# A change to a kernel

A Trainium2 kernel in raw Bass. Each change is traced through the code before it is run; then its result is given, and at the end why.

## The inputs

From the reference program:

~~~python
D_MODEL = 1024
BATCH = 1
SEQ = 256
DEPTH = 2
CTX_LEN = 256
GRID_W = 64
N_EVEN = (DEPTH + 1) // 2
N_ODD = DEPTH // 2
EPS = 1e-6
MLA_HEADS = 8
QK_NOPE = 64
QK_ROPE = 32
QK_HEAD = QK_NOPE + QK_ROPE
V_HEAD = 64
Q_LORA = 256
KV_LORA = 128
MLA_WIDTH = MLA_HEADS * V_HEAD
ROPE_BASE = 10000.0
ATTN_BLOCK = 128
S5_WIDTH = 512
S5_GROUP = 16
S5_GROUPS = S5_WIDTH // S5_GROUP
S5_STATE = 64
S5_MIN_STEP = 1e-3
S5_MAX_STEP = 1e-1
EVEN_IN = Q_LORA + KV_LORA + QK_ROPE + S5_WIDTH
EVEN_OUT = MLA_WIDTH + S5_WIDTH
HY_WIDTH = D_MODEL
FILT_EMB = 33
FILT_BANDS = (FILT_EMB - 1) // 2
FILT_HIDDEN = 64
SHORT_CONV = 3
HY_MIN_DECAY = -math.log(1e-2) / 1.5
HY_MAX_DECAY = -math.log(1e-2) / 0.3
N_EXPERTS = 64
TOP_K = 6
EXPERT_FF = 256
SHARED_FF = 256
ROUTE_SCALE = 2.5
MOE_BLOCK = 256
kernel_name = 'hybrid_mla_s5_hyena_moe_prefix_dit'
~~~

The reference program's inputs, by name, type and shape:

~~~text
x: float32 [1, 256, 1024]
c: float32 [1, 1024]
ctx: float32 [1, 256, 1024]
c_ctx: float32 [1024]
ada_w: float32 [2, 1024, 6144]
ada_b: float32 [2, 6144]
ev_w_in: float32 [1, 1024, 928]
mla_q_norm: float32 [1, 256]
mla_w_uq: float32 [1, 256, 768]
mla_kv_norm: float32 [1, 128]
mla_w_ukv: float32 [1, 128, 1024]
mla_q_qknorm: float32 [1, 96]
mla_k_qknorm: float32 [1, 96]
s5_lam_re: float32 [1, 2, 32, 64]
s5_lam_im: float32 [1, 2, 32, 64]
s5_log_step: float32 [1, 2, 32]
s5_b_re: float32 [1, 2, 32, 64, 16]
s5_b_im: float32 [1, 2, 32, 64, 16]
s5_c_re: float32 [1, 2, 32, 16, 64]
s5_c_im: float32 [1, 2, 32, 16, 64]
s5_d: float32 [1, 512]
s5_glu_w: float32 [1, 512, 512]
s5_glu_b: float32 [1, 512]
ev_w_out: float32 [1, 1024, 1024]
hy_w_in: float32 [1, 1024, 3072]
hy_conv_w: float32 [1, 3, 3072]
hy_conv_b: float32 [1, 3072]
hy_f_w1: float32 [1, 33, 64]
hy_f_b1: float32 [1, 64]
hy_f_w2: float32 [1, 64, 64]
hy_f_b2: float32 [1, 64]
hy_f_w3: float32 [1, 64, 2048]
hy_f_freq: float32 [1, 64]
hy_bias: float32 [1, 1024]
hy_w_out: float32 [1, 1024, 1024]
moe_router_w: float32 [2, 1024, 64]
moe_router_b: float32 [2, 64]
moe_w_gate: float32 [2, 64, 1024, 256]
moe_w_up: float32 [2, 64, 1024, 256]
moe_w_down: float32 [2, 64, 256, 1024]
moe_sh_gate: float32 [2, 1024, 256]
moe_sh_up: float32 [2, 1024, 256]
moe_sh_down: float32 [2, 256, 1024]
~~~

## The kernel

This version passes the check below. Parts that the changes do not touch are left out, as marked.

~~~python
import math
from contextlib import ExitStack
import numpy as np
import concourse.bass as bass
from concourse import mybir
F32 = mybir.dt.float32
U32 = mybir.dt.uint32
BF16 = mybir.dt.bfloat16
ALU = mybir.AluOpType
ACT = mybir.ActivationFunctionType
AX = mybir.AxisListType
P = 128
D = 1024
KD = D // P
L = 256
# ... lines 16 to 28 left out
NE, TOPK, FF = 64, 6, 256
# ... lines 30 to 33 left out
S, HALF = 64, 32
STATIC = 4
# ... lines 36 to 42 left out
FIRST, GROUP = 4, 12
SECOND, FILL_AT, LATER = 9, 11, 16
# ... lines 45 to 50 left out
GU, HT, DN, ACC = 0, 1, 2, 4
OV_SEL, OV_INDEX, OV_TURNED, OV_HIDDEN, OV_HIDDEN_TURNED, OV_ROWS, OVD = 2, 8, 10, 11, 12, 13, 13
OVP = 6
RPT = TOPK
WEXP = KD * FF * 2 + (FF // P) * D
ADC = 512
NADC = 2 * 6 * D // ADC
# ... lines 58 to 63 left out
    out, at = {}, 0
# ... lines 65 to 74 left out
MCST, NMCST = offsets((("tri", P), ("iota", S), ("iota_more", L - S), ("tok", 2), ("row", 2), ("beyond", 1)))
# ... lines 76 to 95 left out
class Chain:
    def __init__(self, eng, semaphore, sem):
        self.eng, self.own, self.sem, self.n, self.counts = eng, semaphore, sem, 0, {}
# ... lines 99 to 102 left out
    def then(self, ins, name):
        self.counts[name] = self.counts.get(name, 0) + 1
        ins.then_inc(self.sem(name), 1)
        self.eng.wait_ge(self.sem(name), self.counts[name])
def program(nc, A):
    with ExitStack() as ctx:
        sems = {}
        def sem(name):
            if name not in sems:
                sems[name] = ctx.enter_context(nc.semaphore(name))
            return sems[name]
        NAR = 53200
        ar = ctx.enter_context(nc.sbuf_tensor("arena", [P, NAR], F32))
        ps = ctx.enter_context(nc.psum_tensor("ps", [P, 8, 512], F32))
# ... lines 117 to 125 left out
        def at(a, width, rows=P):
            return ar[0:rows, a:a + width]
        r_cst, r_cols, r_x, r_h = region(NCST), region(NCOLS), region(KD * L), region(2 * KD * L)
        r_mod, r_ones, r_row = region(192), region(P), region(1024)
        r_eps, r_st, r_flag, r_pad = region(1), region(34), region(2), region(3)
# ... lines 131 to 140 left out
        xT = tiles(r_x, KD, L)
        hT = tiles(r_h, KD, 2 * L)
        hX = tiles(r_h, KD, L)
        sqX = tiles(r_h + KD * L, KD, L)
# ... lines 145 to 150 left out
        parts = sqX[:, 0]
# ... lines 152 to 244 left out
        order = at(r_tab + 8 * NE + 24, NE, 1).bitcast(U32)
# ... lines 246 to 248 left out
        def rt_at(i, n):
            base, first = (r_row, 0) if i < 16 else (r_keep + 8 * NE, 16) if i < 24 else (m2 + 2 * D, 24)
            return at(base + NE * (i - first), n)
# ... lines 252 to 255 left out
        unsorted = rt_at(24, 2 * P).rearrange("p (k t) -> p k t", k=2)
        unsorted_t = rt_at(28, 2 * P).rearrange("p (k t) -> p k t", k=2)
        sorting = rt_at(32, P)
        loads, ahead = rt_at(34, NE), rt_at(35, NE)
# ... lines 260 to 263 left out
        def mcst(name, i=0, n=None):
            a, w = MCST[name]
            return at(r_mc + a + i, w if n is None else n)
# ... lines 267 to 287 left out
        def down_loads(t, li):
            def loads(last):
                return sum(0 if whole(i) else 2 if i < 2 else 3 for i in range(t % 2, last + 1, 2))
            return li * loads(LAST - t % 2) + loads(t)
        def triple_loads(t, li):
            def loads(last):
                return sum(2 if split_gate_up(c) else 1 for i in range(t % 2, last + 1, 2)
                           for c, _ in columns_of(i + 1) if c not in FIXED_COLUMNS)
            return li * loads(LAST - t % 2) + loads(t)
        TABLES = 1 + NSETS
        def table_of(n, groups=1):
            a = L + 3 * NR * (n % SG)
            return ps[:, HT, a:a + 3 * NR * groups]
# ... lines 301 to 347 left out
        def scol(li, j, k, m=0):
            return mod[:, li, j, k, m:m + 1]
# ... lines 350 to 357 left out
        def ada_chunk(pe, i):
            c, first, last_one = (i - FIRST, FIRST, LATER - 1) if i < LATER else (i - LATER, LATER + 1, NADC - 1)
# ... lines 360 to 368 left out
            for half in range(2):
                if i not in FAR:
                    pe.wait_ge(sem(f"ada_in{half}"), 16 * (near(i) - FIRST + 1))
                for k in range(4):
                    a = 2 * (GROUP - 1 - c)
                    w = far_half(i, half) if i in FAR else ada_half(i, half)
                    last = pe.matmul(ps[32 * k:32 * k + 2 * GROUP, 7, :], scz[:, 4 * half + k, a:a + 2 * GROUP], w[:, k],
                                     start=i == first and half == 0, stop=i == last_one and half == 1, skip_group_check=True)
# ... lines 377 to 408 left out
        def _(sp):
# ... lines 410 to 422 left out
            load(xT, A["xT"], "x_in")
# ... lines 424 to 469 left out
            def router_loads(li):
                load(rw, A["router_w"][li], "rw_in")
                load(rt_at(0, NE), A["router_b"][li:li + 1].broadcast_to([P, NE]), "rw_in")
                load(at(r_mc, NMCST), A["mcst"], "rw_in")
            def moe_loads(li):
                sp.wait_ge(sem("x_mixed"), KD * (li + 1))
# ... lines 476 to 478 left out
                def expert_at(c):
                    return sp.value_load(order[0:1, c:c + 1], min_val=0, max_val=NE - 1)
# ... lines 481 to 502 left out
                sp.wait_ge(sem("tables_ready"), TABLES * li + 1)
                first = {3: expert_at(3)}
                half_loads((3,), first, 0, False)
                first[4] = expert_at(4)
                half_loads((3,), first, 0, True)
                for n, part in enumerate((slice(0, FRONT), slice(FRONT, GUW))):
                    sp.wait_ge(sem("sh_gu"), 2 * li + n + 1)
                    load(wring[:, SHARED, part], A["w_experts"][li, first[4]][:, part], "w_gu0")
                half_loads((4,), first, 0, True)
# ... lines 512 to 543 left out
                def more(s, i):
                    sp.wait_ge(sem(f"ov_d{li}"), i * OVD + OVD * NE * (s - 1) + 1)
                    e = sp.value_load(order[0:1, bass.ds(i, 1)], min_val=0, max_val=NE - 1)
# ... lines 547 to 599 left out
            for q in range(4):
                sp.wait_ge(sem("moe_x"), KD + 2 * (q + 1))
                load(A["out"][:, 2 * q:2 * q + 2], xT[:, 2 * q:2 * q + 2], "out_done")
            sp.wait_ge(sem("out_done"), 64)
        @block.gpsimd
        def _(pool):
            ch = Chain(pool, sem("pool_chain"), sem)
            ch.then(pool.memset(ones, 1.0), "ones_ready")
            pads = at(r_pad, 1)
# ... lines 609 to 616 left out
            def squared(out_a, out_b, a, b):
# ... lines 618 to 630 left out
            squared(pair_a, pair_b, A8, B8)
            a, b, src, n = pair_a, pair_b, tree, 16
            for out in (est[:, 0:8], tree[:, 0:4], est[:, 0:2], st[:, 2:3]):
# ... lines 634 to 637 left out
                if n > 1:
                    squared(step_a, step_b, a, b)
# ... lines 640 to 647 left out
            def moe_pool(li):
                ov_pad = at(r_pad + 1 - li, 1)
# ... lines 650 to 653 left out
                pool.wait_ge(sem("tables_ready"), TABLES * (li + 1))
# ... lines 655 to 663 left out
            moe_pool(1)
        @block.tensor
        def _(pe):
            def mm(out, lhsT, rhs, start, stop, skip=False):
                return pe.matmul(out, lhsT, rhs, start=start, stop=stop, skip_group_check=skip)
            def idle_products(bank, n):
                for _ in range(n):
                    mm(ps[:, bank, :], ident, at(r_cst, 512), True, True)
            def sum_squares(src, bank, n):
                for k in range(KD):
# ... lines 674 to 681 stand in the diff
                spread_roots(bank, use)
            def spread_roots(bank, use):
                pe.wait_ge(sem("rr_ready"), use + 1)
                for t in range(2):
                    last = mm(ps[:, bank, L + t * P:L + (t + 1) * P], rr[:, t:t + 1].broadcast_to([P, P]), ident, True, True)
                last.then_inc(sem("norm_mm"), 1)
            def chunk_kernels(half):
                bank = (0, 3)[half]
                if half == 0:
                    pe.wait_ge(sem("s5_tables"), 3)
# ... lines 692 to 694 left out
                for i in range(2):
                    for d in range(2):
                        j0 = 0 if d == 0 else 1
                        off = (2 * i + d) * TW
                        for b, tab in ((bdr, ctr), (bdi, ctn)):
                            for q in range(4):
                                g = 8 * half + 4 * i + q
                                last = mm(ps[32 * q:32 * q + 32, bank, off:off + TW], b[:, 2 * g + d],
# ... lines 703 to 715 left out
            pe.wait_ge(sem("squared"), 2)
            sum_squares(hT, 0, 512).then_inc(sem("norm_mm"), 1)
# ... lines 718 to 757 left out
            pe.wait_ge(sem("squared"), 4)
# ... lines 759 to 790 left out
            def head_sum(h, bank, n, src, of_keys):
                q, row = head_tile(h, of_keys)
                return mm(ps[32 * q:32 * q + 32, bank, 0:n], pick2[:, 1 - row:33 - row], src, row == 0, row == 1)
# ... lines 794 to 885 left out
            def s5_outputs(p):
                def out_of(i, g):
                    return ps[XCH * i:XCH * (i + 1), 3 + g % 2, p * TW:(p + 1) * TW]
                pair = (2 * p, 2 * p + 1)
                for g in pair:
                    for i in range(4):
                        mm(out_of(i, g), U[:, 8 * i + g, XCH:2 * XCH], toep[:, 8 * i + g], True, False)
                for d in range(2):
                    j0 = 1 - d
                    for r, tab in ((0, ctr), (1, ctn)):
                        for i in range(4):
                            for g in pair:
# ... lines 898 to 952 left out
            for j in range(KD):
                for k in range(4, KD):
                    last = mm(ps[:, j // 2, (j % 2) * L:(j % 2 + 1) * L], w_s5[:, k - 4, j * P:(j + 1) * P], zT[:, k - 4], False, k == KD - 1, skip=True)
                last.then_inc(sem("mix_mm"), 1)
            def moe_pe(li):
                def turn(out, in_, one, first):
                    return mm(out, in_, one, True, True) if first else pe.transpose(out, in_, one)
                def gate_up_of(n):
                    for k in range(KD):
                        if n == NG - 1 and k == LAST_FRONT:
                            pe.wait_ge(sem("w_back"), 16 * 3 * (li + 1))
                        for c, rows in column_tiles(n):
                            last = mm(ps[rows, GU, :], xgT[n % 2][:, k, rows], gate_up(slot_of(c), k), k == 0, k == KD - 1)
# ... lines 966 to 1023 left out
                    for f in range(2):
                        last = mm(acc(k), w_down(SHARED, f, k // 4)[:, (k % 4) * P:(k % 4 + 1) * P], hTs[:, f], k == 0 and f == 0, False, skip=True)
                    return last
                shared_gate_up(0)
                pe.wait_ge(sem("route"), 4 * li + 1)
                pe.wait_ge(sem("route_copied"), 6 * li + 5)
                m0, m1_ = rt_at(10, NE), rt_at(11, NE)
                mm(ps[:, 0, 0:NE], mcst("tri"), m0, True, True)
                mm(ps[:, 0, NE:2 * NE], ones, m0, True, False)
                mm(ps[:, 0, NE:2 * NE], mcst("tri"), m1_, False, True)
                mm(ps[:, 0, 2 * NE:3 * NE], ones, m0, True, False)
# ... lines 1035 to 1046 stand in the diff
                last.then_inc(sem("route_mm"), 1)
                shared_gate_up(2)
                pe.wait_ge(sem("route"), 4 * (li + 1))
                mm(ps[0:1, 0, 3 * NE:4 * NE], extent, ident[:, 0:NE], True, True).then_inc(sem("route_mm"), 1)
                pick_rows(0)
                shared_gate_up(3, range(0, 4))
                shared_gate_up(3, range(4, KD)).then_inc(sem("sh_gu"), 1)
                find_tokens(0)
                def filler(n, ks):
                    return to_tokens(n - 1, ks)
                def shared_part(n, last):
# ... lines 1058 to 1062 left out
                for n in range(NG):
# ... lines 1064 to 1089 left out
                    if n < NSETS:
                        pe.wait_ge(sem("tables_ready"), TABLES * li + 2 + n)
                    pe.wait_ge(sem("h_done"), li * NG + n + 1)
                    for f in range(2):
                        last = turn(ps[:, HT, f * P:(f + 1) * P], hh[:, f * P:(f + 1) * P], ident, f == 0)
# ... lines 1095 to 1122 left out
                def more(s, i):
# ... lines 1124 to 1126 left out
                    for t in range(2):
                        last = mm(ps[0:S, HT, 0:2], sel[:, 0, t], sel[:, 1, t, 0:2], t == 0, t == 1)
# ... lines 1129 to 1135 left out
                    for k in range(KD):
                        last = mm(ps[0:S, GU, :], xgT[0][:, k, 0:S], gate_up(0, k), k == 0, k == KD - 1)
                    last.then_inc(ovp, 1)
                    pe.wait_ge(ovd, i * OVD + OVD * base + OV_HIDDEN)
                    for f in range(2):
                        last = turn(ps[:, HT, f * S:(f + 1) * S], hh[0:S, f * P:(f + 1) * P], ident[0:S, 0:S], f == 0)
# ... lines 1142 to 1196 left out
            def mixed(j, k):
                return mm(ps[:, 4 + j // 2, (j % 2) * L:(j % 2 + 1) * L], hyo[:, k, j * P:(j + 1) * P], zt[:, k], j % 2 == 0 and k == 0, k == KD - 1, skip=True)
            for k in range(KD):
                pe.wait_ge(sem("squared"), 12 + k + 1)
                g = k % 4
                last = mm(ps[32 * g:32 * g + 32, 0, 0:L], ones[:, 0:32], sqX[:, k], k < 4, k >= 4, skip=True)
# ... lines 1203 to 1251 left out
            for k in range(4):
                pe.wait_ge(sem("yh_ready"), k + 1)
                for j in range(KD):
                    mixed(j, k)
# ... lines 1256 to 1258 left out
            for k in (4, 5):
                pe.wait_ge(sem("yh_ready"), k + 1)
                for j in range(KD):
                    mixed(j, k)
            for j in range(KD):
                for k in (6, 7):
                    if j == 0:
                        pe.wait_ge(sem("yh_ready"), k + 1)
                    last = mixed(j, k)
                last.then_inc(sem("mix_mm"), 1)
            moe_pe(1)
        @block.scalar
        def _(act):
            ch = Chain(act, sem("act_chain"), sem)
            def f(out, in_, func, **kw):
                return act.activation(out, in_, func, **kw)
# ... lines 1275 to 1277 left out
            def rms(bank, n, count, name, rows=P, width=D, out=None):
                act.wait_ge(sem(name), count)
                return f(out if out is not None else stx[:, 0:n], ps[0:rows, bank, 0:n], ACT.Sqrt, scale=1.0 / width, bias=at(r_eps, 1, rows))
            act.wait_ge(sem("x_in"), 16)
            ch.then(f(hT[:, :, L:2 * L], xT, ACT.Square), "squared")
            act.wait_ge(sem("s5p_in"), 16)
            ch.then(f(sm(0), s5("lst"), ACT.Exp), "s5_step")
            act.wait_ge(sem("ctx_in"), 16)
            ch.then(f(hT[:, :, 0:L], cx, ACT.Square), "squared")
            act.wait_ge(sem("args_ready"), 1)
            ch(f(sm(4), sm(1), ACT.Exp))
# ... lines 1289 to 1295 left out
            for k in range(KD):
                f(hT[:, k, L:2 * L], hT[:, k, L:2 * L], ACT.Identity, scale=scol(0, 1, k), bias=scol(0, 0, k)).then_inc(sem("h_x"), 1)
# ... lines 1298 to 1303 left out
            ch.then(f(sql[0], ql.rearrange("p k t -> p (k t)"), ACT.Square), "squared")
            act.wait_ge(sem("s5_tables"), 1)
            ch.then(f(sql[1], kvl, ACT.Square), "squared")
# ... lines 1307 to 1325 left out
            def square_head(n):
                if n < 4:
                    ch.then(f(sqq[:, n], qh[:, 2 * n:2 * n + 2].rearrange("p h t -> p (h t)"), ACT.Square), "sq_head")
                else:
# ... lines 1330 to 1333 left out
                    ch.then(f(sqh[:, n % 3], kh[:, n - 4], ACT.Square), "sq_head")
# ... lines 1335 to 1351 left out
            def head_rms(out, bank, n, count):
                act.wait_ge(sem("rot_mm"), count)
                ch.then(f(out, ps[:, bank, 0:n], ACT.Sqrt, scale=1.0 / QKH, bias=at(r_eps, 1)), "qrms")
# ... lines 1355 to 1377 left out
            f(at(r_pad + 2, 1), at(r_eps, 1), ACT.Exp)
            for n in range(2 * HEADS):
# ... lines 1380 to 1382 left out
                ch.then(f(prob[:, n % 3], ps[:, score_bank[n % 3], :], ACT.Exp, scale=QKH ** -0.5, bias=at(r_st + n, 1), accum_out=at(r_st + 16 + n, 1)), "exp_done")
# ... lines 1384 to 1388 left out
            f(at(r_pad + 2, 1), at(r_eps, 1), ACT.Gelu_apprx_tanh)
# ... lines 1390 to 1396 left out
            f(at(r_pad + 2, 1), at(r_eps, 1), ACT.Sigmoid)
            for j in range(4):
                act.wait_ge(sem("glu_mm"), j // 2 * 2 + 2)
                ch.then(f(yT.rearrange("p i t c -> p i (t c)")[:, j], ps[:, 5 + j // 2, (j % 2) * L:(j % 2 + 1) * L], ACT.Sigmoid, bias=col("glub", j)), "glu_sig")
            def square_as_added(name, count):
                f(at(r_pad + 2, 1), at(r_eps, 1), ACT.Sqrt)
                for k in range(KD):
                    act.wait_ge(sem(name), count + k + 1)
                    f(sqX[:, k], xT[:, k], ACT.Square).then_inc(sem("squared"), 1)
            def shifted(li, use, jsh):
                for k in range(KD):
# ... lines 1408 to 1417 stand in the diff
                ch.then(f(rt_at(2, 2 * NE), ps[:, 5, L:L + 2 * NE], ACT.Exp, scale=-1.0), "rexp")
                for n in range(4):
                    act.wait_ge(sem("hrow_mm"), 5 * li + n + 1)
                    ch.then(f(rows_of[:, n // 2, (n % 2) * 512:(n % 2 + 1) * 512], ps[:, n, :], ACT.Copy), "route_copied")
                act.dma_start(scr["h_scr"].rearrange("(t p) n -> p t n", p=P), rows_of).then_inc(sem("hscr_out"), 16)
                act.wait_ge(sem("hrow_mm"), 5 * (li + 1))
                ch.then(f(unsorted_t.rearrange("p t n -> p (t n)"), ps[:, 3, 0:2 * P], ACT.Copy), "route_copied")
                act.wait_ge(sem("sh_gu"), 2 * li + 1)
                f(sgs, ps[:, 6, :], ACT.Silu).then_inc(sem("sh_sg"), 1)
                def picked_rows(n):
                    act.wait_ge(sem("picked_mm"), li * NG + n + 1)
                    f(xgT[n % 2][:, 0:4].rearrange("p k t -> p (k t)"), ps[:, DN, :], ACT.Copy).then_inc(sem("xt_act"), 1)
                picked_rows(0)
                for n in range(NG):
# ... lines 1432 to 1436 left out
                    f(sg, ps[:, GU, 0:FF], ACT.Silu).then_inc(sem("sg_ready"), 1)
# ... lines 1438 to 1447 left out
                def more(s, i):
                    act.wait_ge(sem(f"ov_p{li}"), i * OVP + OVP * NE * (s - 1) + 3)
                    f(sg[0:S], ps[0:S, GU, 0:FF], ACT.Silu).then_inc(sem(f"ov_a{li}"), 1)
                overflow(act, more, most_tokens(li, act))
            moe_act(0)
            square_as_added("moe_x", 0)
# ... lines 1454 to 1457 left out
            for n in range(6):
# ... lines 1459 to 1472 left out
                elif n < 4:
                    act.wait_ge(sem("hf_ready"), 4 * (n - 1))
                    ch.then(f(hsq[:, n - 2::2], hf[:, n - 2::2], ACT.Square), "squared")
                elif n == 4:
# ... lines 1477 to 1493 left out
                    ch.then(f(hns, ps[:, 3, 0:8], ACT.Sqrt, bias=at(r_eps, 1)), "yh_terms")
# ... lines 1495 to 1501 left out
        def _(dve):
            ch = Chain(dve, sem("dve_chain"), sem)
            tt, ts, stt = dve.tensor_tensor, dve.tensor_scalar, dve.scalar_tensor_tensor
            M, AD, SU = ALU.mult, ALU.add, ALU.subtract
            ch(dve.memset(at(r_eps, 1), EPS))
# ... lines 1507 to 1513 left out
            def cmul(o, a, b, t):
                ch(tt(t, a[1], b[1], M))
                ch(tt(o[0], a[0], b[0], M))
                ch(tt(o[0], o[0], t, SU))
# ... lines 1518 to 1520 left out
            def reduced(out, x, t, quarter):
                ch(ts(t, x, 1.0 / TWO_PI, 0.25 * quarter, M, AD))
                ch(ts(t, t, ROUND, None, AD))
                ch(ts(t, t, ROUND, None, SU))
                ch(stt(out, t, -PI_HI, x, M, AD))
                ch(stt(out, t, -PI_LO, out, M, AD))
                if quarter:
                    ch(ts(out, out, quarter * math.pi / 2, None, AD))
                ch(ts(out, out, PI_SAFE, -PI_SAFE, ALU.min, ALU.max))
            ch(ts(sm(7), s5("lre"), -1e-4, None, ALU.min))
# ... lines 1531 to 1533 left out
            ch(ts(sm(10), sm(8), 0.0, None, AD))
            reduced(sm(3), sm(10), sm(9), 1)
            ch.then(ts(sm(9), sm(9), 0.0, None, M), "args_ready")
# ... lines 1537 to 1552 left out
            ch(ts(B8[:, 0], pw[:, 1, 8], -1.0, None, M))
# ... lines 1554 to 1556 left out
            for v, src, r in ((hT[:, :, 0:L], cx, rs0[:, 0:L]), (hT[:, :, L:2 * L], xT, rs0[:, L:2 * L])):
# ... lines 1558 to 1561 left out
            ch.then(ts(mod[:, 0, 1], mod[:, 0, 1], 1.0, None, AD), "args_ready")
            def normed(li, use, bank, jsh):
                if jsh == 3:
                    ch(tt(folded, ident[:, 0:NE], ident[:, NE:P], AD))
                dve.wait_ge(sem("rms_ready"), (4, 6, 7)[use])
                ch.then(dve.reciprocal(rr, at(r_st, 2)), "rr_ready")
                dve.wait_ge(sem("norm_mm"), (5, 8, 10)[use])
                for k in range(KD):
                    stt(hX[:, k], xT[:, k], scol(li, jsh + 1, k), ps[:, bank, L:2 * L], M, M).then_inc(sem("hx_scaled"), 1)
            for k in range(KD):
                ts(hT[:, k, 0:L], hT[:, k, 0:L], scol(0, 1, k, 1), scol(0, 0, k, 1), M, AD).then_inc(sem("h_ctx"), 1)
# ... lines 1573 to 1576 left out
            ch(ts(sm(17), pw[:, 0, 1], -1.0, None, AD))
            ch(tt(sm(18), sm(7), sm(16), M))
            ch(tt(sm(19), s5("lim"), sm(16), M))
            ch(ts(sm(19), sm(19), -1.0, None, M))
# ... lines 1581 to 1588 left out
            def b_tables(q):
                if q >= 2:
                    dve.wait_ge(sem("bt_turned"), 4 * (q - 1))
                for d in range(2):
# ... lines 1593 to 1602 left out
                    ch(tt(o[0], o[0], bt_tmp, SU))
# ... lines 1604 to 1610 left out
            def chunk_table(i):
# ... lines 1612 to 1624 left out
                elif step == 2:
                    ch(tt(o, o, t, SU))
# ... lines 1627 to 1630 left out
                else:
                    ins = stt(q.rearrange("p g j c -> p g (j c)"), q.rearrange("p g j c -> p g (j c)"), -1.0,
                              t.rearrange("p g j c -> p g (j c)"), M, SU)
# ... lines 1634 to 1638 left out
            ch(stt(ql[:, 0], ql[:, 0], col("qn", 0), rsx[:, 0:L], M, M))
            ch.then(stt(ql[:, 1], ql[:, 1], col("qn", 1), rsx[:, 0:L], M, M), "lat_normed")
            dve.wait_ge(sem("rms_ready"), 3)
            ch(dve.reciprocal(stx, stx))
            ch.then(stt(kvl, kvl, col("kvn"), stx, M, M), "lat_normed")
# ... lines 1644 to 1662 left out
            for b in range(4):
                dve.wait_ge(sem("rot_mm"), 4 + b + 1)
                v = qh[:, 2 * b:2 * b + 2].rearrange("p h t -> p (h t)")
                ch.then(stt(v, v, col("qqk", rows=QKH), ps[0:QKH, turning[b], :], M, M), "qh_normed")
            dve.wait_ge(sem("qrms"), 2)
            ch.then(dve.reciprocal(rkq[:, 0:2 * L], rkq[:, 0:2 * L]), "kh_normed")
            def rope(first, v):
                for b in range(4):
                    dve.wait_ge(sem("rot_mm"), first + b + 1)
# ... lines 1672 to 1676 left out
            for h in range(HEADS):
                dve.wait_ge(sem("rot_mm"), 20 + h + 1)
                ch.then(stt(kh[:, h], kh[:, h], col("kqk", rows=QKH), ps[0:QKH, turning[h % 4], :], M, M), "kh_normed")
# ... lines 1680 to 1687 left out
            for n in range(2 * HEADS + 1):
                if n < 2 * HEADS:
                    dve.wait_ge(sem("scores_done"), n + 1)
                    ch(dve.tensor_reduce(at(r_st + 32, 1), ps[:, score_bank[n % 3], :], AX.X, ALU.max))
                    ch.then(ts(at(r_st + n, 1), at(r_st + 32, 1), -QKH ** -0.5, None, M), "max_done")
                if n >= 1:
# ... lines 1694 to 1696 left out
                    ch.then(ts(prob[:, k % 3], prob[:, k % 3], at(r_st + 33, 1), None, M), "prob_ready")
# ... lines 1698 to 1713 left out
            attend_out(dve, ch, HEADS // 2 - 1)
            dve.wait_ge(sem("y_mm"), 1)
            ch.then(dve.tensor_copy(ys.rearrange("p t (q b) c -> p b q t c", b=2)[:, 0],
                                    ps[:, 3, :].rearrange("p (q t c) -> p q t c", t=T5, c=C5)), "y_evicted")
            for j in range(4):
                dve.wait_ge(sem("glu_sig"), j + 1)
                if j == 0:
                    dve.wait_ge(sem("glu_mm"), 4)
                ch.then(tt(zT[:, j], zT[:, j], yT.rearrange("p i t c -> p i (t c)")[:, j], M), "s5_out")
            dve.wait_ge(sem("modc_ready"), 1)
# ... lines 1724 to 1732 stand in the diff
                ch(dve.tensor_copy(rt[:, :, :, 0], mcst("tok").unsqueeze(2).broadcast_to([P, 2, NE])))
                ch(dve.tensor_copy(rparts[:, :, :, 0], mcst("tok").unsqueeze(2).broadcast_to([P, 2, NE])))
                ch(dve.tensor_copy(rank_at[:, 0:2], mcst("iota", 0, 2)))
                ch(dve.tensor_copy(rank_at[:, NE - 2:], mcst("iota", BIG - 2, 2)))
                placed = rank_at[:, 2:NE - 2].rearrange("p (g m) -> p g m", m=3)
                ch(dve.tensor_copy(placed[:, :, 0], mcst("iota", 2, TRIPLES)))
                for m in range(2):
                    ch(dve.tensor_copy(placed[:, :, 1 + m], mcst("iota", BIG, NE - BIG).rearrange("p (g m) -> p g m", m=2)[:, :, m]))
# ... lines 1741 to 1746 stand in the diff
                ch(dve.reciprocal(T(2, 2), T(2, 2)))
                def both(i):
                    return T(i, 2).rearrange("p (t e) -> p t e", t=2)
                def over_experts(v):
                    return v.unsqueeze(2).broadcast_to([P, 2, NE])
                s_, b_, gt, eq, cum, w_ = both(2), both(14), both(10), both(7), both(12), both(12)
                top = rt_at(5, 16).rearrange("p (t c) -> p t c", t=2)
                need = rt_at(9, 2)
                ch(tt(b_, s_, T(0).unsqueeze(1).broadcast_to([P, 2, NE]), AD))
                for t in range(2):
                    ch(dve.max(top[:, t], b_[:, t]))
# ... lines 1758 to 1768 stand in the diff
                ch(dve.reciprocal(need, need))
# ... lines 1770 to 1780 stand in the diff
                ch(dve.tensor_reduce(rank, ahead, AX.X, AD))
                for h in range(2):
# ... lines 1783 to 1788 stand in the diff
                        tt(hot[n % 2].rearrange("p t (h s) -> p t h s", h=2), mcst("iota").unsqueeze(1).unsqueeze(1).broadcast_to([P, 2, 2, S]),
                           slots.unsqueeze(3).broadcast_to([P, 2, 2, S]), ALU.is_equal).then_inc(sem("hot_ready"), 1)
                        return
                    c = columns_of(n)[0][0]
                    ch(tt(hot[n % 2][:, :, 0:S], mcst("iota").unsqueeze(1).broadcast_to([P, 2, S]), pos[:, :, c:c + 1].broadcast_to([P, 2, S]), ALU.is_equal))
                    tt(hot[n % 2][:, :, S:].rearrange("p t (h s) -> p t h s", h=2), mcst("iota", 0, HALF).unsqueeze(1).unsqueeze(1).broadcast_to([P, 2, 2, HALF]),
# ... lines 1795 to 1801 stand in the diff
                ch(dve.tensor_copy(rt[:, :, :, 1], by_rank[:, :, NE:]))
                ch(tt(ahead, counts, folded, M))
                ch(dve.tensor_reduce(count, ahead, AX.X, AD))
                ch(ts(extent, rank, float(BIG), float(HALF), ALU.is_ge, M))
                ch(ts(crowded, count, float(HALF), None, ALU.is_gt))
                ch(tt(extent, extent, crowded, M))
                ch.then(tt(extent, extent, count, AD), "route")
                def one_hot(out, slots, e):
                    return tt(out, slots.unsqueeze(1).broadcast_to([P, 2, S]), pos[:, :, bass.ds(e, 1)].broadcast_to([P, 2, S]), ALU.is_equal)
                def one_hots(q):
                    a, b = SG * q, min(SG * (q + 1), NG)
                    if a in (0, MIDDLE):
                        c, g = columns_of(a)[0][0], a % SG
                        ch(tt(selg[:, :, g].rearrange("p t (h s) -> p t h s", h=2), mcst("iota").unsqueeze(1).unsqueeze(1).broadcast_to([P, 2, 2, S]),
# ... lines 1816 to 1819 left out
                    ch(tt(selg[:, :, g:g + n, 0:S], mcst("iota").unsqueeze(1).unsqueeze(1).broadcast_to([P, 2, n, S]),
                          of_groups[:, :, :, 0].unsqueeze(3).broadcast_to([P, 2, n, S]), ALU.is_equal))
                    for t in range(2):
                        ins = tt(selg[:, t, g:g + n, S:].rearrange("p g (h s) -> p g h s", h=2), mcst("iota", 0, HALF).unsqueeze(1).unsqueeze(1).broadcast_to([P, n, 2, HALF]),
                                 of_groups[:, t, :, 1:3].unsqueeze(3).broadcast_to([P, n, 2, HALF]), ALU.is_equal)
                        ch(ins) if t == 0 else ch.then(ins, "sel_ready")
                def tables(q):
# ... lines 1827 to 1829 left out
                    ch(ts(tokf[:, a:b], tab[:, :, 0], -1.0, None, AD))
# ... lines 1831 to 1836 left out
                    ch.then(dve.tensor_reduce(wtab[S + HALF:, t:b], tab[S + HALF:, t - a:, 2 * NR + 1:3 * NR], AX.X, AD), "tables_ready")
# ... lines 1838 to 1842 left out
                ch(tt(rest, rt[:, :, :, 1], rparts[:, :, :, 1], SU))
                ch(dve.tensor_copy(rparts[:, :, :, 2], rest))
                ch(tt(rest, rest, rparts[:, :, :, 2], SU))
                ch(dve.tensor_copy(rparts[:, :, :, 3], rest))
                picked_rows(0)
                dve.wait_ge(sem("route_mm"), 4 * (li + 1))
                ch(dve.tensor_reduce(need[0:1, 0:1], ps[0:1, 0, 3 * NE:4 * NE], AX.X, ALU.max))
                ch(dve.tensor_copy(flags[:, li:li + 1], need[0:1, 0:1]))
# ... lines 1851 to 1859 left out
                for t in range(2):
                    ch(ts(shift[:, t], small[:, t], float(HALF), float(HALF), ALU.is_ge, M))
                    ch(tt(small[:, t], small[:, t], shift[:, t], AD))
                def rest_of_rows(n):
                    dve.wait_ge(sem("y_act"), 2 * (li * NG + n) + 2)
                    tt(yb[:, 2], yr, yb[:, 1], SU).then_inc(sem("y_dve"), 1)
                for n in range(NG):
# ... lines 1867 to 1872 left out
                    ts(oh[:, n % 2] if n < NG - 1 else oh_last, mcst("iota", 0, L), tokf[:, n:n + 1], None, ALU.is_equal).then_inc(sem("oh_ready"), 1)
# ... lines 1874 to 1876 left out
                    stt(hh, sg, wtab[:, n:n + 1], ps[:, GU, FF:2 * FF], M, M).then_inc(sem("h_done"), 1)
# ... lines 1878 to 1884 left out
                    dve.tensor_copy(hT2.rearrange("p f t -> p (f t)"), ps[:, HT, 0:2 * P]).then_inc(sem("hT_ready"), 1)
# ... lines 1886 to 1894 left out
                    tt(yr, ps[:, DN:DN + 2, :].rearrange("p b n -> p (b n)"), yb[:, 0], SU).then_inc(sem("y_dve"), 1)
# ... lines 1896 to 1900 left out
                def more(s, i):
# ... lines 1902 to 1908 left out
                    oc(one_hot(sel[:, 0], iota_last if s == L // S else mcst("iota_more", (s - 1) * S, S), i))
                    oc(dve.tensor_copy(sel[:, 1, :, 0:2], rt[:, :, bass.ds(i, 1)].rearrange("p t e c -> p t (e c)")))
                    dve.wait_ge(ovp, i * OVP + OVP * base + 1)
                    found = ps[0:S, HT, 0:2]
                    oc(ts(ov[:, 1:2], found[:, 0:1], 0.0, mcst("beyond")[0:S], ALU.is_equal, M))
                    oc(tt(ov[:, 1:2], ov[:, 1:2], found[:, 0:1], AD))
                    oc(ts(ib[:, 0:1], ov[:, 1:2], -1.0, None, AD))
                    oc(dve.tensor_copy(ov[:, 0:1], found[:, 1:2]))
                    oc(ts(ov[:, 3:4], found[:, 0:1], -1.0, None, AD))
                    oc(dve.memset(ov[:, 2:3], 0.0))
                    oc(ts(ov_oh, mcst("iota", 0, L)[0:S], ov[:, 3:4], None, ALU.is_equal))
# ... lines 1920 to 1923 left out
                    oc(stt(hh[0:S], sg[0:S], ov[:, 0:1], ps[0:S, GU, FF:2 * FF], M, M))
                    dve.wait_ge(ovp, i * OVP + OVP * base + 4)
                    oc(dve.tensor_copy(hT2[:, :, 0:S], ps[:, HT, 0:2 * S].rearrange("p (f t) -> p f t", f=2)))
# ... lines 1927 to 1930 left out
                for j in range(KD):
                    dve.wait_ge(sem("sc_mm"), (li + 1) * SUMS - (KD - 1 - j) // 2)
                    stt(xT[:, j], acc(j), scol(li, 5, j), xT[:, j], M, AD).then_inc(sem("moe_x"), 1)
            moe_dve(0)
            normed(1, 1, 0, 0)
            def filter_argument(i):
# ... lines 1937 to 1940 left out
                ch(ts(a, ps[0:FH, 4 + i, 0:L], col("fb1" if i == 0 else "fb2", rows=FH), col("freq", rows=FH), AD, M))
                reduced(at(hsc, L, FH), a, t, 0)
                ch.then(ts(t, t, 0.0, None, M), "hid_arg")
# ... lines 1944 to 1948 left out
            def filter_directions():
                dve.wait_ge(sem("squared"), 22)
                ch(tt(hsq[:, 0:2], hsq[:, 0:2], hsq[:, 2:4], AD))
                dve.wait_ge(sem("ada_mm"), NEAR)
                ch(tt(zd, hf[:, 0:2], hf[:, 2:4], SU))
                ch.then(tt(hf[:, 0:2], hf[:, 0:2], hf[:, 2:4], AD), "hf_sums")
                ch.then(tt(hf[:, 2], hsq[:, 0], hsq[:, 1], AD), "hf_sums")
            def filter_ends(w):
                for c in range(2):
# ... lines 1958 to 1962 left out
                    ins = tt(H[:, 1, half], *((even, odd) if w == 0 else (odd, even)), SU)
                    ch(ins) if c == 0 else ch.then(ins, "spectrum_read")
            def filtered_ends(c):
                for w, Z in enumerate((ZR, ZS)):
# ... lines 1967 to 1969 left out
                    ins = tt(Z[:, 1], *((even, odd) if w == 0 else (odd, even)), SU)
                    ch(ins) if w == 0 else ch.then(ins, "spectrum_read")
            def filtered(c):
# ... lines 1973 to 1976 left out
                ch(tt(ytmp, ytmp, yr_, SU))
                ch(tt(yr_[:, 0], ytmp[:, 0], ytmp[:, 1], AD))
                ch(tt(yr_[:, 1], ytmp[:, 0], ytmp[:, 1], SU))
# ... lines 1980 to 1982 left out
                ch(tt(ys_[:, 0], ytmp[:, 0], ytmp[:, 1], SU))
                ch.then(tt(ys_[:, 1], ytmp[:, 0], ytmp[:, 1], AD), "Y_ready")
            def convolved(j):
# ... lines 1986 to 1988 left out
                ch(stt(by_time, sums, hns[:, j:j + 1], by_time, M, AD))
                ch.then(tt(zt[:, j], zt[:, j], x0[:, j], M), "yh_ready")
            def short_filters(n):
                dve.wait_ge(sem("hyp_evicted"), n + 1 if n < 5 else n + 2)
                for j in range(4):
                    c = 4 * HYP[n] + j
                    p_in, o = pp[:, n % 2, j], short(c)
                    if n < 5:
                        ch(ts(o, p_in, col("convw", 24 + c), col("convb", c), M, AD))
                    ch(stt(o[:, 1:L], p_in[:, 0:L - 1], col("convw", c), o[:, 1:L], M, AD))
                    ins = stt(o[:, 0:L - 1], p_in[:, 1:L], col("convw", 48 + c), o[:, 0:L - 1], M, AD)
                    ch(ins) if j < 3 else ch.then(ins, "conv_done")
            def modulation_sum(n):
                i = LATER + 2 * n
                for half in range(2):
                    dve.wait_ge(sem(f"ada_in{half}"), 16 * (near(i) - FIRST + 1))
                    for k in range(4):
                        w, c = ada_half(i, half)[:, k], scz[:, 4 * half + k, 2 * GROUP - 2:2 * GROUP - 1]
                        ins = ts(ada_sums[n], w, c, None, M) if half == 0 and k == 0 else stt(ada_sums[n], w, c, ada_sums[n], M, AD)
# ... lines 2008 to 2037 left out
            filtered(0)
            dve.wait_ge(sem("modc_ready"), 2)
            ch(tt(modc[:, 64:], modc[:, 64:], col("ada_b", 128, 64).rearrange("p (c m) -> p c m", m=2), AD))
            ch(ts(mod[:, 1, 4], mod[:, 1, 4], 1.0, None, AD))
            filtered_ends(1)
            dve.wait_ge(sem("yh_terms"), KD + 1)
            ch(dve.reciprocal(hns, hns))
            for j in range(4):
                convolved(j)
            filtered(1)
# ... lines 2048 to 2056 stand in the diff
    return np.ascontiguousarray(w.reshape(k // P, P, n).transpose(1, 0, 2))
def columns(v):
    return v.reshape(-1, P).T
def constants():
    c = np.zeros((P, NCST), np.float32)
    def put(name, v):
        a, w = CST[name]
        c[:v.shape[0], a:a + w] = v
    put("ident", np.eye(P, dtype=np.float32))
    t = np.arange(L)
    nf = ROPE // 4
# ... lines 2068 to 2089 left out
    C, S = np.cos(w).astype(np.float32), np.sin(w).astype(np.float32)
# ... lines 2091 to 2093 left out
    put("is", tiles_of(np.ascontiguousarray(S.T) / np.float32(L)))
# ... lines 2095 to 2102 left out
def routing_constants():
    c = np.zeros((P, NMCST), np.float32)
    p = np.arange(P, dtype=np.float32)[:, None]
    for name, v in (("tri", np.triu(np.ones((P, P)), 1)), ("iota", p.T[:, :S]), ("iota_more", np.arange(S, L)[None]), ("tok", p + [1, 1 + P]),
                    ("row", p * RPT + [1, 1 + P * RPT]), ("beyond", p + 1e6)):
# ... lines 2108 to 2110 left out
def laid_out(i):
# ... lines 2112 to 2150 left out
    return {
        "cols": cols, "s5p": s5p, "cst": constants(), "hcst": hyena_constants(), "mcst": routing_constants(),
        "ada_w": np.ascontiguousarray(i["ada_w"].reshape(2, KD, P, 12, ADC).transpose(0, 3, 2, 1, 4)).reshape(NADC, P, KD, ADC),
        "xT": tiles_of(np.ascontiguousarray(i["x"][0].T)), "ctxT": tiles_of(np.ascontiguousarray(i["ctx"][0].T)),
# ... lines 2155 to 2174 left out
~~~

## The check

Each version is built for the chip and then run in the instruction-level simulator with its race detector on. The run must end, and the outputs must be finite and agree with the reference within bounds. A version can fail by a data race, a semaphore race, a deadlock, NaN or inf, wrong values, a read of memory that it has not written, or a refusal by the build. The simulator fills memory that was never written with NaN and refuses most reads of bytes that still belong to an earlier tile.

## Change 1, to the kernel above

~~~diff
--- before.py
+++ after.py
@@ -674,8 +674,11 @@
                     last = mm(ps[:, bank, 0:n], ones, src[:, k], k == 0, k == KD - 1)
                 return last
             def token_norms(first, bank, use):
-                for k in range(KD):
-                    pe.wait_ge(sem("squared"), first + k + 1)
+                for k in (0, 1, KD - 2, KD - 1):
+                    if k == 0:
+                        pe.wait_ge(sem("squares_summed"), use // 2 + 1)
+                    if k == KD - 2:
+                        pe.wait_ge(sem("squared"), first + KD)
                     for t in range(2):
                         last = mm(ps[:, bank, t:t + 1], sqX[:, k, t * P:(t + 1) * P], ones[:, 0:1], k == 0 and t == 0, k == KD - 1, skip=True)
                 last.then_inc(sem("norm_mm"), 1)
@@ -1035,12 +1038,12 @@
                 mm(ps[:, 0, 2 * NE:3 * NE], ones, m1_, False, True).then_inc(sem("route_mm"), 1)
                 shared_gate_up(1, range(0, 4))
                 pe.wait_ge(sem("route"), 4 * li + 2)
+                mm(ps[0:1, HT, 0:NE], mcst("tok", 0, 1), sorting[:, 0:NE], True, True).then_inc(sem("route_mm"), 1)
+                pe.wait_ge(sem("route"), 4 * li + 3)
                 for t in range(2):
                     last = pe.transpose(ps[:, 3, t * P:(t + 1) * P], unsorted[:, t], ident)
                 last.then_inc(sem("hrow_mm"), 1)
                 shared_gate_up(1, range(4, KD)).then_inc(sem("sh_gu"), 1)
-                pe.wait_ge(sem("route"), 4 * li + 3)
-                mm(ps[0:1, GU, 0:NE], mcst("tok", 0, 1), sorting[:, 0:NE], True, True).then_inc(sem("route_mm"), 1)
                 pe.wait_ge(sem("route_copied"), 6 * (li + 1))
                 for t in range(2):
                     last = mm(ps[:, 2, t * P:(t + 1) * P], unsorted_t[:, t], sorting, True, True)
@@ -1408,10 +1411,13 @@
                     act.wait_ge(sem("hx_scaled"), KD * use + k + 1)
                     f(hX[:, k], hX[:, k], ACT.Identity, bias=scol(li, jsh, k)).then_inc(sem("hx_ready"), 1)
             def moe_act(li):
-                square_as_added("x_mixed", KD * li)
+                f(at(r_pad + 2, 1), at(r_eps, 1), ACT.Sqrt)
+                for k in range(0, KD, 2):
+                    act.wait_ge(sem("x_mixed"), KD * li + k + 2)
+                    f(sqX[:, k:k + 2], xT[:, k:k + 2], ACT.Square).then_inc(sem("squared"), 2)
                 ch.then(rms((4, 0)[li], 2, 4 + 5 * li, "norm_mm", out=at(r_st, 2)), "rms_ready")
+                f(at(r_pad + 2, 1), at(r_eps, 1), ACT.Exp)
                 shifted(li, 2 * li, 3)
-                f(at(r_pad + 2, 1), at(r_eps, 1), ACT.Exp)
                 act.wait_ge(sem("logits"), 2 * li + 1)
                 ch.then(f(lt, ps[:, 5, 0:L], ACT.Copy), "route_copied")
                 act.wait_ge(sem("logits"), 2 * li + 2)
@@ -1724,9 +1730,18 @@
             ch(tt(modc[:, 16:64], modc[:, 16:64], col("ada_b", 32, 96).rearrange("p (c m) -> p c m", m=2), AD))
             for li, j in ((0, 4), (1, 1)):
                 ch(ts(mod[:, li, j], mod[:, li, j], 1.0, None, AD))
-            for j in range(KD):
-                dve.wait_ge(sem("mix_mm"), j // 2 * 2 + 2)
-                stt(xT[:, j], ps[:, j // 2, (j % 2) * L:(j % 2 + 1) * L], scol(0, 2, j), xT[:, j], M, AD).then_inc(sem("x_mixed"), 1)
+            def sum_squares(first, pair):
+                dve.wait_ge(sem("squared"), first + 2 * (pair + 1))
+                return tt(sqX[:, 0:2], sqX[:, 0:2], sqX[:, 2 * pair:2 * pair + 2], AD)
+            def mixed(li, first, bank, mixes):
+                for j in range(KD):
+                    dve.wait_ge(sem("mix_mm"), mixes + j // 2 * 2 + 2)
+                    stt(xT[:, j], ps[:, bank + j // 2, (j % 2) * L:(j % 2 + 1) * L], scol(li, 2, j), xT[:, j], M, AD).then_inc(sem("x_mixed"), 1)
+                    if j == 3:
+                        ch(sum_squares(first, 1))
+                    if j == 5:
+                        sum_squares(first, 2).then_inc(sem("squares_summed"), 1)
+            mixed(0, 4, 0, 0)
             def moe_dve(li):
                 normed(li, 2 * li, (4, 0)[li], 3)
                 dve.wait_ge(sem("rw_in"), 48 * (li + 1))
@@ -1741,6 +1756,7 @@
                 ch(ts(iota_last, mcst("iota_more", 2 * S, S), float(S), None, AD))
                 dve.wait_ge(sem("rexp"), li + 1)
                 ch(dve.memset(sorting, 0.0))
+                ch(ts(loads[:, 0:STATIC], mcst("iota", 0, STATIC), -1.0, 1e6, M, AD))
                 def T(i, n=1):
                     return rt_at(i, NE * n)
                 ch(ts(T(2, 2), T(2, 2), 1.0, None, AD))
@@ -1758,11 +1774,9 @@
                 ch(tt(gt, b_, over_experts(top[:, :, TOPK - 1]), ALU.is_gt))
                 ch(tt(eq, b_, over_experts(top[:, :, TOPK - 1]), ALU.is_equal))
                 ch(dve.tensor_reduce(need, gt, AX.X, AD))
-                ch(ts(need, need, -1.0, float(TOPK), M, AD))
                 for t in range(2):
-                    ch(dve.tensor_tensor_scan(cum[:, t], eq[:, t], eq[:, t], 0.0, AD, ALU.bypass))
-                ch(tt(cum, cum, over_experts(need), ALU.is_le))
-                ch(tt(eq, eq, cum, M))
+                    ch(dve.tensor_tensor_scan(cum[:, t], eq[:, t], eq[:, t], need[:, t:t + 1], AD, ALU.bypass))
+                ch(stt(eq, cum, float(TOPK), eq, ALU.is_le, M))
                 ch.then(tt(gt, gt, eq, AD), "route")
                 ch(tt(w_, gt, s_, M))
                 ch(dve.tensor_reduce(need, w_, AX.X, AD))
@@ -1770,11 +1784,8 @@
                 ch(ts(need, need, ROUTE_SCALE, None, M))
                 ch(tt(unsorted[:, :, NE:], w_, over_experts(need), M))
                 dve.wait_ge(sem("route_mm"), 4 * li + 1)
-                ch(stt(unsorted[:, :, 0:NE], ps[:, 0, 0:2 * NE].rearrange("p (t e) -> p t e", t=2), 1.0, gt, AD, M))
-                ch.then(ts(unsorted[:, :, 0:NE], unsorted[:, :, 0:NE], -1.0, None, AD), "route")
                 counts = ps[:, 0, 2 * NE:3 * NE]
-                ch(stt(loads, counts, float(NE), mcst("iota"), M, SU))
-                ch(ts(loads[:, 0:STATIC], mcst("iota", 0, STATIC), -1.0, 1e6, M, AD))
+                ch(stt(loads[:, STATIC:], counts[:, STATIC:], float(NE), mcst("iota", STATIC, NE - STATIC), M, SU))
                 ch(tt(ahead, loads, folded, M))
                 ch(dve.tensor_reduce(own, ahead, AX.X, AD))
                 ch(ts(ahead, loads, own, None, ALU.is_gt))
@@ -1783,6 +1794,8 @@
                     rows = slice(h * NE, (h + 1) * NE)
                     ins = ts(sorting[rows, h * NE:(h + 1) * NE], rank_at[rows], rank[rows], None, ALU.is_equal)
                     ch(ins) if h == 0 else ch.then(ins, "route")
+                ch(stt(unsorted[:, :, 0:NE], ps[:, 0, 0:2 * NE].rearrange("p (t e) -> p t e", t=2), 1.0, gt, AD, M))
+                ch.then(ts(unsorted[:, :, 0:NE], unsorted[:, :, 0:NE], -1.0, None, AD), "route")
                 def hot_columns(n):
                     if n in (0, MIDDLE):
                         slots = unsorted[:, :, 0:2] if n == 0 else pos[:, :, NE - 2:]
@@ -1795,7 +1808,7 @@
                        pos[:, :, c + 1:c + 3].unsqueeze(3).broadcast_to([P, 2, 2, HALF]), ALU.is_equal).then_inc(sem("hot_ready"), 1)
                 hot_columns(0)
                 dve.wait_ge(sem("route_mm"), 4 * li + 2)
-                ch.then(ts(order, ps[0:1, GU, 0:NE], -1.0, None, AD), "tables_ready")
+                ch.then(ts(order, ps[0:1, HT, 0:NE], -1.0, None, AD), "tables_ready")
                 dve.wait_ge(sem("route_mm"), 4 * li + 3)
                 by_rank = ps[:, 2, 0:2 * P].rearrange("p (t n) -> p t n", t=2)
                 ch(dve.tensor_copy(pos, by_rank[:, :, 0:NE]))
@@ -2048,9 +2061,7 @@
             short_filters(5)
             for j in range(4, KD):
                 convolved(j)
-            for j in range(KD):
-                dve.wait_ge(sem("mix_mm"), 8 + j // 2 * 2 + 2)
-                stt(xT[:, j], ps[:, 4 + j // 2, (j % 2) * L:(j % 2 + 1) * L], scol(1, 2, j), xT[:, j], M, AD).then_inc(sem("x_mixed"), 1)
+            mixed(1, 22, 4, 8)
             moe_dve(1)
 def tiles_of(w):
     k, n = w.shape
~~~

### Trace

1. Hunks in order.
 - PE `token_norms`: k runs over (0, 1, 6, 7) instead of 0..7; waits on new `squares_summed` and on `squared`.
 - PE routing: the order product moves ahead of the `unsorted` transposes and goes from bank GU=0 to bank HT=1; the waits on `route` 2 and 3 change places.
 - ACT `moe_act`: squares in pairs, `squared` raised by 2; the dummy Exp moves before `shifted`.
 - DVE: `sum_squares` and `mixed(li, first, bank, mixes)`, writing `sqX[:, 0:2]`.
 - DVE: `loads[:, 0:STATIC]` is written early.
 - DVE top-k: the scan is seeded by `need`, with one fused stt.
 - DVE: the slot computation moves after `sorting`; `loads[:, STATIC:]` is written alone.
 - DVE: `order` reads bank HT.
 - DVE end: `mixed(1, 22, 4, 8)`.

2. Counts on `squared`. Before MoE 0: x, ctx, `sql[0]` and `sql[1]` give 4, matching `first`=4. ACT pairs raise it to 6, 8, 10, 12. `square_as_added("moe_x", 0)` brings 20, matching PE's `12 + k + 1`. The filter squares bring 22, matching `filter_directions`. The second call has `first`=22. All totals equal those of the old single increments.

3. Can the DVE/ACT/PE handshake stall? For li=0, DVE j=0..3 raises `x_mixed` to 4. ACT k=0 needs 2 and k=2 needs 4, giving `squared`=8. At j=3 DVE waits for 4+2*2=8: met. j=4, 5 raise `x_mixed` to 6, ACT reaches 10, and DVE at j=5 waits for 4+2*3=10: met. j=6, 7 give `x_mixed` 8 and `squared` 12. PE needs `squares_summed` 1, then `squared` 12. For li=1: `x_mixed` is 8+k+2 and the waits are 26, 28, 30. `mix_mm` waits become `8 + j // 2 * 2 + 2`, as before, with banks 4..7. No cycle.

4. Is the sum whole? After j=3, tiles 0, 1 hold 0+2 and 1+3; after j=5 they hold 0+2+4 and 1+3+5. PE adds tiles 0, 1, 6, 7: eight squares, once each. The second DVE sum reads what the first wrote; the first is wrapped in `ch(...)`. The second only raises `squares_summed`, and the stts after it touch `xT`, not `sqX`. PE waits before k=0, and before k=6 on `first + KD`.

5. Does anything else write `sqX[:, 0:2]` meanwhile? ACT writes pair 0 before DVE's wait is met and then writes only tiles 2..7. DVE reads pair 1 after 8 and pair 2 after 10, while ACT's next pair still waits for a later `x_mixed`. For li=0, the next ACT square into tile 0 follows `moe_x`, far behind PE's `norm_mm`. Earlier users of the region are ordered through `x_mixed` before ACT's write, which now waits for a higher value than before.

6. `squares_summed` index: `use // 2 + 1`. `normed` is called with `2 * li`, so uses 0 and 2 give 1 and 2. The use 1 path sums with its own quadrant products after `12 + k + 1`; `norm_mm` values 4, 5 then 6, 7, 8 then 9, 10 agree with `token_norms` serving only uses 0 and 2. The start flag `k == 0 and t == 0` clears the bank once; column 1 then finds its bits clear and overwrites, per the Trainium skill's PSUM page.

7. An ACT increment of 2: is it legal? The Trainium skill's overview says DMA semaphores must increment by 16 and compute semaphores by 1. Read strictly, that is a risk of refusal. The text concerns the unit chosen rather than naming a build error, and no printed line settles it. It stays as residual risk. As for races, the semaphore has one producer, ACT, whose queue is strict FIFO, so no other increment can meet these waits.

8. Dummy Exp: it now follows the rms Sqrt. `shifted` uses Identity, which is a cheap filler in every set. The later `rexp` still runs Exp. The target `r_pad + 2` is only a scratch word of ACT in printed lines. No value changes.

9. Bank HT. PE writes `ps[0:1, HT, 0:NE]`, bank 1. Its last visible user is ACT's row copy `ps[:, n, :]` with n=1. `route_copied` per layer is: `lt` 1, rows 2..5, `unsorted_t` 6. PE already waited on `6 * li + 5`, so the copies from banks 0..3 are finished. No group is open there in printed lines. Where `shared_gate_up` writes is left out, except that its gate half is read from bank 6. `shared_gate_up(0)` runs before that wait, while ACT may still read banks 0..3, so it at least avoids them.

10. Next writer of bank 1: `find_tokens(0)`, whose tables lie in HT from column 256. PE waits `route` >= 4*(li+1) before `pick_rows(0)`. DVE reads `order` from bank 1 and waits for its completion in `ch.then`, earlier in its stream than the fourth `route`. Closed.

11. Why not bank 0: DVE may still be reading `ps[:, 0, 0:2 * NE]` for the slots while PE makes the order product. PE's next write of bank 0 is now the extent product, behind the fourth `route`. No collision there.

12. `route` order. li=0: 1 = gt, 2 = sorting, 3 = unsorted slots, 4 = extent. PE at 2 reads `sorting[:, 0:NE]`: memset, then both row halves, the h=1 write carrying the increment after h=0 was awaited. PE at 3 transposes `unsorted`, both halves written. The later product of `unsorted_t` and `sorting` sits behind both. `route_mm` still counts 1 routing, 2 order, 3 by_rank, 4 extent. `hot_columns(0)` reads `unsorted` after `ch.then` awaited it. DVE's wait for `route_mm` 2 needs only `route` 2, already raised.

13. Top-k. Old: running ties <= 6 - need. New: need + running ties <= 6. With need=5 and ties at positions a<b: cum is 6 at a and 7 at b, so only a is kept; the old form gave 1<=1 and 2<=1. Same result, exact in fp32. The seed `need[:, t:t + 1]` is a [P,1] fp32 SBUF operand; the Trainium skill's VectorE page speaks of a pointer scalar of `tensor_tensor_scan`, so the form exists. `need` (slot 9), `eq` (7, 8), `gt` (10, 11) and `cum` (12, 13) are disjoint. `need` is reused only after both scans are awaited. The stt gives (cum <= 6) * eq, in place at equal addresses.

14. `loads`. Columns 0:4 get 1e6 - iota early, in slot 34; `sorting` takes 32, 33 and `unsorted` 24..27. `mcst` was waited for by `rw_in` 48*(li+1). Columns 4: get counts*64 - iota with 60 columns on each operand. Nothing printed writes slot 34 in between: T and top use slots below 16. All 64 columns are written before `tt(ahead, loads, folded, M)`. Only one operand, `counts`, is in PSUM. Values equal the old ones. Other names placed over slot 34 are in left-out lines.

15. Weighing. No printed line yields a race, a stall or a changed value. The riskiest new access is the order product in bank 1, closed towards ACT by `route_copied` 6*li+5 and towards PE's reuse by `route` 4*(li+1). Residual risk lies in the increment of 2, the banks of `shared_gate_up` and the aliases of slot 34. The forecast is that the version passes.

Verdict before the run: it passes the check (chance of passing: 84 in 100).

### Result

The version passed the check. It also gave the right result on a Trainium2 chip.

## Why change 1 passed

A near version failed with a data race:

~~~text
PsumBankConflict: PSUM bank conflict (core 0): PE WRITE(ps) and the earlier DVE READ(ps) both use PSUM bank 0, partitions 0-31, and nothing orders them: the earlier instruction is DVE instruction #345 and engine PE is only synchronized with DVE instructions through #344.
[cut]
~~~

From that version to this one:

~~~diff
--- before.py
+++ after.py
@@ -1039,5 +1039,5 @@
                 shared_gate_up(1, range(0, 4))
                 pe.wait_ge(sem("route"), 4 * li + 2)
-                mm(ps[0:1, GU, 0:NE], mcst("tok", 0, 1), sorting[:, 0:NE], True, True).then_inc(sem("route_mm"), 1)
+                mm(ps[0:1, HT, 0:NE], mcst("tok", 0, 1), sorting[:, 0:NE], True, True).then_inc(sem("route_mm"), 1)
                 pe.wait_ge(sem("route"), 4 * li + 3)
                 for t in range(2):
@@ -1809,5 +1809,5 @@
                 hot_columns(0)
                 dve.wait_ge(sem("route_mm"), 4 * li + 2)
-                ch.then(ts(order, ps[0:1, GU, 0:NE], -1.0, None, AD), "tables_ready")
+                ch.then(ts(order, ps[0:1, HT, 0:NE], -1.0, None, AD), "tables_ready")
                 dve.wait_ge(sem("route_mm"), 4 * li + 3)
                 by_rank = ps[:, 2, 0:2 * P].rearrange("p (t n) -> p t n", t=2)
~~~

The easiest place to break is PE's order product, which now starts after `pe.wait_ge(sem("route"), 4 * li + 2)`. That count comes from the second `sorting` half. It covers the earlier read of `counts` in bank 0, but not the later DVE `stt` that reads `ps[:, 0, 0:2 * NE]` for the slots.

With `ps[0:1, GU, 0:NE]`, where GU is 0, PE can write bank 0 during that read. The message says that DVE #345 reads bank 0, partitions 0-31, and that PE is synchronized only through #344. It prints no source lines: #344 is likely the second `sorting` half and #345 likely the slot `stt`.

In the original kernel the slots raised `route` to `4 * li + 2`, before `sorting` raised it to `4 * li + 3`, and the order product waited for `4 * li + 3`, so the same bank was safe.

`ps[0:1, HT, 0:NE]` puts the product in bank 1. The ACT copy out of that bank is covered by `pe.wait_ge(sem("route_copied"), 6 * li + 5)`. DVE reads `order` after `route_mm` reaches `4 * li + 2` and finishes before it raises the fourth `route`.

The deciding rule, from the message and the Trainium skill's PSUM page, is that two engines must be ordered on the same bank and quadrant, even at different columns.

The trace in hindsight. The forecast was right. Steps 9 to 12 decided it, and step 11 named the very conflict that the near version met.

Step 1 is false: "the waits on `route` 2 and 3 change places". They stand in the order 2, 3 both before and after. Wait 3 moved ahead of the transposes, and the order product moved from behind wait 3 to behind wait 2.

Steps 9 and 11 leaned on left-out `shared_gate_up` writes, step 10 on left-out `find_tokens` code, and step 14 on unseen aliases of slot 34. The pass settles for this build the doubt in step 7: an ACT increment of 2 is accepted, and the chip run gave the right result with it. The pass found no fault in the unseen banks and aliases.

To carry over. When a matmul is moved behind an earlier semaphore count, list every other engine's access, read or write, to its PSUM bank and quadrant that falls after that count, whatever the columns, and check that the matmul is ordered with each or writes another bank or quadrant whose users are ordered.
